# A change to a kernel

A Trainium2 kernel in Tile for eight cores. Each change is traced through the code before it is run; then its result is given, and at the end why.

## The inputs

From the reference program:

~~~python
D_MODEL = 1024
BATCH = 1
SEQ = 512
DEPTH = 2
N_A = DEPTH // 2
N_B = DEPTH - N_A
HG_HEADS = 8
HG_EXPAND = 128
HG_FDIM = HG_HEADS * HG_EXPAND
HG_HEAD_V = D_MODEL // HG_HEADS
HG_CHUNK = 64
DA_HEADS = 8
DA_HEAD_DIM = D_MODEL // (2 * DA_HEADS)
DA_V_DIM = 2 * DA_HEAD_DIM
DA_QDIM = DA_HEADS * 2 * DA_HEAD_DIM
DA_VDIM_TOTAL = DA_HEADS * DA_V_DIM
Q_BLOCK = 128
REL_BUCKETS = 32
REL_MAX_DIST = 128
D_FF = 2816
CONV_W = 3
EPS = 1e-6
kernel_name = 'yoco_hgrn2_diffattn_convffn'
_drawn_inputs = setup_float32
def setup_float32(seed: int = 0) -> dict:
    key = jax.random.key(0)
    ks = jax.random.split(key, 22)
    def nrm(k, shape, scale):
        return jax.random.normal(k, shape, jnp.float32) * scale
    def gain(k, shape):
        return 1.0 + nrm(k, shape, 0.02)
    D = D_MODEL
    return {
        'x': nrm(ks[0], (BATCH, SEQ, D), 1.0),
        'a_w_in': nrm(ks[1], (N_A, D, 3 * HG_FDIM + HG_HEADS * HG_HEAD_V), D ** -0.5),
        'a_w_out': nrm(ks[2], (N_A, HG_HEADS * HG_HEAD_V, D), (HG_HEADS * HG_HEAD_V) ** -0.5),
        'a_gnorm': gain(ks[3], (N_A, HG_HEADS * HG_HEAD_V)),
        'a_lb_logits': nrm(ks[4], (N_A + 1, HG_FDIM), 0.5),
        'b_w_q': nrm(ks[5], (N_B, D, DA_QDIM), D ** -0.5),
        'b_w_o': nrm(ks[6], (N_B, DA_VDIM_TOTAL, D), DA_VDIM_TOTAL ** -0.5),
        'b_lam_q1': nrm(ks[7], (N_B, DA_HEAD_DIM), 0.1),
        'b_lam_k1': nrm(ks[8], (N_B, DA_HEAD_DIM), 0.1),
        'b_lam_q2': nrm(ks[9], (N_B, DA_HEAD_DIM), 0.1),
        'b_lam_k2': nrm(ks[10], (N_B, DA_HEAD_DIM), 0.1),
        'b_subln': gain(ks[11], (N_B, DA_V_DIM)),
        'kv_norm': gain(ks[12], (D,)),
        'kv_w': nrm(ks[13], (D, DA_QDIM + DA_VDIM_TOTAL), D ** -0.5),
        'rel_table': nrm(ks[14], (REL_BUCKETS, DA_HEADS), 0.5),
        'norm_mix': gain(ks[15], (DEPTH, D)),
        'norm_ffn': gain(ks[16], (DEPTH, D)),
        'ffn_w_up': nrm(ks[17], (DEPTH, D, 2 * D_FF), D ** -0.5),
        'ffn_conv_w': nrm(ks[18], (DEPTH, CONV_W, 2 * D_FF), CONV_W ** -0.5),
        'ffn_conv_b': nrm(ks[19], (DEPTH, 2 * D_FF), 0.02),
        'ffn_w_down': nrm(ks[20], (DEPTH, D_FF, D), D_FF ** -0.5),
        'final_norm': gain(ks[21], (D,)),
    }
def setup_float32(seed=0):
    import zlib
    import numpy as np
    out = dict(_drawn_inputs(seed))
    spreads = {}
    factors = {'a_gnorm': 4.178,
     'b_lam_k1': 24.272,
     'b_lam_q2': 21.912,
     'b_lam_k2': 33.955,
     'b_subln': 24.53,
     'kv_norm': 4.083,
     'norm_ffn': 2.907,
     'final_norm': 7.537,
     'b_lam_q1': 8.0,
     'ffn_conv_b': 2.777}
    for name, (base, spread) in spreads.items():
        noise = np.random.default_rng([zlib.crc32(name.encode()), seed]).standard_normal(out[name].shape)
        drawn = base * np.exp(spread * noise) if base else spread * noise
        out[name] = __import__('jax').numpy.asarray(drawn.astype(out[name].dtype))
    for name, factor in factors.items():
        out[name] = (out[name] * factor).astype(out[name].dtype)
    return out
def setup_inputs():
    return {k: jnp.asarray(v).astype(jnp.bfloat16) for k, v in setup_float32(0).items()}
~~~

## The kernel

This version passes the check below.

~~~python
import math
import numpy as np
import ml_dtypes
from concourse import mybir
import concourse.bass as bass
BF = mybir.dt.bfloat16
F32 = mybir.dt.float32
HF = mybir.dt.float16
U8 = mybir.dt.uint8
ALU = mybir.AluOpType
AF = mybir.ActivationFunctionType
AX = mybir.AxisListType
EPS = 1e-6
GROUPS = [list(range(8))]
LAMBDA_INIT = 0.8 - 0.6 * math.exp(-0.3 * 1)
NEG = -1e30
MS = (128, 128, 96)
R8 = ("core_a", "core_b", "hbm")
def input_shard_spec():
    return {
        "a_gnorm": (None, R8),
        "a_lb_logits": (None, R8),
        "norm_ffn": (None, R8),
        "a_w_out": (None, None, R8),
        "b_w_q": (None, None, R8),
        "b_w_o": (None, None, R8),
        "ffn_w_down": (None, R8, None),
        "rel_table": (None, R8),
    }
def _bucket(n):
    n = max(n, 0)
    if n < 16:
        return n
    v = np.log(np.float32(max(n, 1)) / np.float32(16)) / np.float32(math.log(128 / 16))
    return min(16 + int(np.float32(v) * np.float32(16)), 31)
def _consts():
    eye = np.eye(128, dtype=np.float32)
    anti = eye[::-1].copy()
    s = np.arange(128)
    mask = ((s[:, None] <= s[None, :]) & (s[:, None] // 64 == s[None, :] // 64)).astype(np.uint8)
    onehot = np.zeros((33, 640), np.float32)
    for m in range(640):
        rel = 511 - m
        onehot[_bucket(rel) if rel >= 0 else 32, m] = 1.0
    fold = np.zeros((128, 256), np.float32)
    for p in range(128):
        fold[p, 7 + 8 * (p % 16)] = 1.0
    place = np.zeros((128, 1920), np.float32)
    place[:, 896:1024] = eye
    m4 = (s[:, None] // 4 == s[None, :] // 4).astype(np.float32)
    b = lambda a: a.astype(ml_dtypes.bfloat16)
    return dict(eye=b(eye), anti=b(anti), mask=mask, onehot=b(onehot), fold=b(fold), place=b(place), m4=m4)
def kernel(tc, ins, outs):
    nc = tc.nc
    V, A, P, T, SP = nc.vector, nc.scalar, nc.gpsimd, nc.tensor, nc.sync
    C = {k: nc.inline_tensor(v, name="kc_" + k) for k, v in _consts().items()}
    rk = nc.sync.partition_id()
    rkp = nc.gpsimd.partition_id()
    ds = bass.ds
    out_flat = outs[0][0].flatten()
    with (
        tc.sbuf_pool(name="w", bufs=1) as wp,
        tc.sbuf_pool(name="a", bufs=1) as ap_,
        tc.sbuf_pool(name="t", bufs=2) as tp,
        tc.tile_pool(name="dr", bufs=1, space=bass.MemoryType.DRAM) as dr,
        tc.tile_pool(name="psm", bufs=4, space=bass.MemoryType.PSUM) as psm,
        tc.tile_pool(name="pss", bufs=4, space=bass.MemoryType.PSUM) as pss,
    ):
        def mm():
            return psm.tile([128, 512], F32, name="mm", tag="mm")
        def sm():
            return pss.tile([128, 512], F32, name="sm", tag="sm")
        def smb():
            return pss.tile([128, 1024], BF, name="smb", tag="sm")
        xsb = wp.tile([128, 4, 1024], BF, name="xsb", tag="e0")
        xv = ins["x"][0].rearrange("(n p) d -> p n d", p=128)
        ident = wp.tile([128, 128], BF, name="ident")
        stg = wp.tile([24, 128], BF, name="stg")
        stb = wp.tile([6, 128], BF, name="stb")
        stc = wp.tile([16, 352], BF, name="stc")
        win = wp.tile([128, 4, 8, 128], BF, name="win", tag="e2")
        wiv = ins["a_w_in"][0].rearrange("(k p) (s f) -> p s k f", p=128, s=4)
        anti = wp.tile([128, 128], BF, name="anti")
        onehot = wp.tile([33, 640], BF, name="onehot")
        tab = wp.tile([33, 1], BF, name="tab")
        V.memset(tab[:], NEG)
        mask = wp.tile([128, 128], U8, name="mask")
        ones = wp.tile([128, 128], BF, name="ones")
        onesf = wp.tile([128, 256], F32, name="onesf")
        negh = wp.tile([128, 4], F32, name="negh")
        xc = wp.tile([128, 4, 128], BF, name="xc")
        cw = ins["ffn_conv_w"][:, :, :].rearrange("l t (g c) -> (l t g) c", g=2)
        cb = ins["ffn_conv_b"][:, :].rearrange("l (g c) -> (l g) c", g=2)
        lamv = wp.tile([128, 4, 64], BF, name="lamv")
        kvw = ins["kv_w"][:, :].rearrange("d (s c) -> s d c", s=2)
        def wtile(name, tag=None):
            return wp.tile([128, 8, 128], BF, name=name, tag=tag or name)
        def colw(t, src):
            SP.dma_start(out=t[:], in_=src.rearrange("(k p) c -> p k c", p=128))
        wout, wk, wq, wv, wo = wtile("wout", "e3"), wtile("wk"), wtile("wq"), wtile("wv"), wtile("wo")
        wup = [wp.tile([128, 2, 8, 352], BF, name=f"wup{l}") for l in range(2)]
        wdn = [wp.tile([128, 3, 1024], BF, name="wdn0"), None]
        def load_up(l):
            uv = ins["ffn_w_up"][l].rearrange("(k p) (g c) -> p g k c", p=128, g=2)
            for g in range(2):
                SP.dma_start(out=wup[l][:, g], in_=uv[:, g, :, ds(rk * 352, 352)])
        def load_dn(l):
            for j, m in enumerate(MS):
                SP.dma_start(out=wdn[l][0:m, j], in_=ins["ffn_w_down"][l][j * 128 : j * 128 + m, :])
        def load_in(s_):
            SP.dma_start(out=win[:, s_], in_=wiv[:, s_, :, ds(rk * 128, 128)])
        A.dma_start(out=stg[0:16, :], in_=ins["norm_mix"][:, :].rearrange("l (k p) -> (l k) p", p=128))
        A.dma_start(out=stg[16:24, :], in_=ins["kv_norm"][:].rearrange("(k p) -> k p", p=128))
        A.dma_start(out=stb[1:3, :], in_=ins["a_lb_logits"][:, :])
        A.dma_start(out=stb[0:1, :], in_=ins["a_gnorm"][:, :])
        P.dma_start(out=stc[0:12, :], in_=cw[:, ds(rkp * 352, 352)])
        P.dma_start(out=stc[12:16, :], in_=cb[:, ds(rkp * 352, 352)])
        P.dma_start(out=stb[3:4, :], in_=ins["b_subln"][:, :])
        P.dma_start(out=stb[4:6, :], in_=ins["norm_ffn"][:, :])
        identh = wp.tile([128, 128], HF, name="identh")
        P.memset(negh[:], -0.5)
        P.memset(ones[:], 1.0)
        P.memset(onesf[:], 1.0)
        SP.dma_start(out=ident[:], in_=C["eye"][:, :])
        with tc.manual_schedule(engines={mybir.EngineType.SP}):
            for n in range(2):
                SP.dma_start(out=xsb[:, n, :], in_=xv[:, n, :])
            load_in(1)
            for n in range(2, 4):
                SP.dma_start(out=xsb[:, n, :], in_=xv[:, n, :])
            load_in(0)
            load_in(2)
            SP.dma_start(out=mask[:], in_=C["mask"][:, :])
            load_in(3)
            SP.dma_start(out=xc[:], in_=xv[:, :, ds(rk * 128, 128)])
            colw(wout, ins["a_w_out"][0])
            load_up(0)
            load_dn(0)
            SP.dma_start(out=onehot[:], in_=C["onehot"][:, :])
            SP.dma_start(out=tab[0:32, :], in_=ins["rel_table"][:, :])
            SP.dma_start(out=anti[:], in_=C["anti"][:, :])
            for i, nm in enumerate(("b_lam_q1", "b_lam_k1", "b_lam_q2", "b_lam_k2")):
                SP.dma_start(out=lamv[:, i, :], in_=ins[nm][0:1, :].to_broadcast([128, 64]))
            colw(wk, kvw[0][:, ds(rk * 128, 128)])
            colw(wq, ins["b_w_q"][0])
            colw(wv, kvw[1][:, ds(rk * 128, 128)])
        fold = wp.tile([128, 256], BF, name="fold")
        m4 = wp.tile([128, 128], F32, name="m4")
        fgain = wp.tile([128, 256], BF, name="fgain")
        fg_src = ins["final_norm"][:].rearrange("(g c) -> g c", g=4)
        fg4 = wp.tile([4, 256], BF, name="fg4")
        sel4 = wp.tile([4, 128], BF, name="sel4")
        csel = nc.inline_tensor(
            (np.arange(4)[:, None] == (np.arange(128)[None, :] % 4)).astype(ml_dtypes.bfloat16), name="kc_sel4"
        )
        H2 = range(2)
        big = [[ap_.tile([128, 8, 256], HF, name=f"rx_{i}{h}") for h in H2] for i in range(5)]
        r_o, r_x1, r_y0, r_x2, r_o2 = big
        r_x3, r_f = r_x1, r_y0
        r_y1 = [t[:].rearrange("p (n g) c -> p n (g c)", n=2) for t in r_o]
        s_o, s_x1, s_x2, s_x3 = [[ap_.tile([128, 8, 2], F32, name=f"sx_{i}{h}") for h in H2] for i in range(4)]
        shared = [t for lst in (*big, s_o, s_x1, s_x2, s_x3) for t in lst]
        with tc.collective(replica_groups=GROUPS, shared_outs=[t[:] for t in shared], sems=24) as cc:
            free_sems = list(cc.sems)
            def xchg(dst, src, **pat):
                s = free_sems.pop(0)
                inc = cc.remote_dma_broadcast_einops(dst, src, remote_sem=s, **pat)
                cc.wait_inc(s, inc, acquire=[dst])
            def gather(dst, src):
                xchg(dst[:], src, repeat="R p f -> S p R f")
            def power(ss, n, dt=F32):
                r = tp.tile([128, n], dt, name=f"rs_r{n}", tag=f"rs_r{n}{dt}", bufs=4)
                P.tensor_tensor(r[:], ss, negh[:, 0:n], op=ALU.pow)
                return r
            def mean(ss, dim, n):
                t = tp.tile([128, n], F32, name=f"rs_t{n}", tag=f"rs_t{n}", bufs=3)
                V.tensor_scalar(t[:], ss, 1.0 / dim, EPS, op0=ALU.mult, op1=ALU.add)
                return t
            def bcast(r, n, name):
                ps = sm()
                for i in range(n):
                    T.matmul(ps[:, i * 128 : (i + 1) * 128], lhsT=r[:, i : i + 1].to_broadcast([128, 128]), rhs=ident[:], start=True, stop=True)
                rb = tp.tile([128, n * 128], F32, name=name, tag="rb", bufs=3)
                A.copy(rb[:], ps[:, 0 : n * 128])
                return rb
            def norm_a(recv, both=False):
                t = tp.tile([128, 2], F32, name="tot", tag="tot", bufs=3)
                V.reduce_sum(t[:], recv[:].rearrange("p r n -> p n r"), axis=AX.X)
                r = power(t[:], 2, HF)
                return r, (power(t[:], 2) if both else None)
            def send_ssq(dst, sq):
                ps = sm()
                for i in range(2):
                    T.matmul(ps[:, i : i + 1], lhsT=sq[:, i * 128 : (i + 1) * 128], rhs=ones[:, 0:1], start=True, stop=True)
                t = tp.tile([128, 2], F32, name="ssend", tag="ssend", bufs=4)
                V.tensor_scalar(t[:], ps[:, 0:2], 1.0 / 1024.0, EPS / 8.0, op0=ALU.mult, op1=ALU.add)
                gather(dst, t[:])
            vec = wp.tile([128, 128], F32, name="vec")
            col = lambda i: vec[:, i : i + 1]
            g0 = vec[:, 0:8]
            gn, subln = col(24), col(27)
            gf = [col(28), col(29)]
            vc = wp.tile([128, 3, 16], F32, name="vc")
            V.memset(vc[:], 0.0)
            convw = lambda l, j, t, g: vc[:, j, l * 6 + t * 2 + g : l * 6 + t * 2 + g + 1]
            convb = lambda l, j, g: vc[:, j, 12 + l * 2 + g : 13 + l * 2 + g]
            hT = wp.tile([128, 8, 512], HF, name="hT", tag="e1")
            ss0 = [tp.tile([128, 2], F32, name=f"ss0{h}", bufs=1) for h in H2]
            rst0, rb0 = [], []
            diag = {}
            ld = tp.tile([128, 1], F32, name="ld", bufs=1)
            lt = tp.tile([128, 1], F32, name="lt", bufs=1)
            la = wp.tile([128, 2], F32, name="la")
            lan = wp.tile([128, 1], F32, name="lan")
            scm = []
            for n in range(4):
                s_ = ap_.tile([128, 128], BF, name=f"scm{n}")
                P.memset(s_[:], 0.0)
                scm.append(s_)
            uu = {}
            for j in range(3):
                u = ap_.tile([128, 2, 514], HF, name=f"u{j}")
                P.memset(u[:, :, 0:2], 0.0)
                uu[0, j] = uu[1, j] = u
            qz = [[ap_.tile([128, 256], HF, name=f"qz{h}{c}") for c in range(2)] for h in H2]
            for h in H2:
                for c in range(2):
                    P.memset(qz[h][c][64 * (1 - c) : 64 * (1 - c) + 64, :], 0.0)
            for l in range(2):
                diag[l] = wp.tile([128, 18, 128], BF, name=f"diag{l}")
            def make_diag(l, j, eng):
                for g in range(2):
                    for t in range(3):
                        i = j * 6 + g * 3 + t
                        if eng == "P":
                            P.tensor_scalar(diag[l][:, i, :], ident[:], convw(l, j, t, g), None, op0=ALU.mult)
                        else:
                            A.activation(diag[l][:, i, :], ident[:], AF.Copy, scale=convw(l, j, t, g))
            def proj(seg, h):
                ps = mm()
                for k in range(8):
                    T.matmul(ps[:, 0:256], lhsT=win[:, seg, k, :], rhs=hT[:, k, h * 256 : (h + 1) * 256], start=(k == 0), stop=(k == 7))
                return ps
            pts = {}
            def x_t(n):
                pts[n] = smb()
                ptv = pts[n][:].rearrange("p (k t) -> p k t", k=8)
                for k in range(8):
                    T.transpose(ptv[:, k, :], xsb[:, n, k * 128 : (k + 1) * 128], ident[:])
            def x_e(n):
                ptv = pts[n][:].rearrange("p (k t) -> p k t", k=8)
                o_ = hT[:, :, n * 128 : (n + 1) * 128]
                V.tensor_tensor(o_[:, 0:5], ptv[:, 0:5], g0[:, 0:5].unsqueeze(2).to_broadcast([128, 5, 128]), op=ALU.mult)
                for k in range(5, 8):
                    A.activation(o_[:, k], ptv[:, k], AF.Copy, scale=g0[:, k : k + 1])
            def x_s(n):
                sc = ss0[n // 2][:, n % 2 : n % 2 + 1]
                jk = tp.tile([128, 1024], BF, name="junk", tag="junk")
                if n % 2:
                    V.scalar_tensor_tensor(jk[:], xsb[:, n], 1.0, xsb[:, n], op0=ALU.mult, op1=ALU.mult, accum_out=sc)
                else:
                    A.activation(jk[:], xsb[:, n], AF.Square, accum_out=sc)
            r0h = []
            def x_norm(h):
                t = mean(ss0[h][:], 1024.0, 2)
                r16 = power(t[:], 2, HF)
                rst0.append(power(t[:], 2))
                r0h.append(r16)
            th, kk, qs, eq, ek, vv, zq, zg, sgl = [], [], [], [], [], [], [], [], []
            bcum = ap_.tile([128, 512], F32, name="bcum")
            bv_ = bcum[:].rearrange("p (c t) -> p c t", t=64)
            gd = tp.tile([128, 8], F32, name="gd", bufs=1)
            G = wp.tile([128, 8], F32, name="G")
            dmid = []
            def gate_f(h):
                ps = proj(1, h)
                rb0.append(bcast(r0h[h], 2, f"rb0{h}"))
                z = tp.tile([128, 256], F32, name="zf", tag="z", bufs=4)
                V.tensor_tensor(z[:], ps[:, 0:256], rb0[h][:], op=ALU.mult)
                t = ap_.tile([128, 256], F32, name=f"th{h}")
                A.activation(t[:], z[:], AF.Tanh, scale=0.5)
                th.append(t)
            def gate_k(h):
                k_ = ap_.tile([128, 256], HF, name=f"kk{h}")
                V.tensor_scalar(k_[:], th[h][:], lan[:], la[:, 0:1], op0=ALU.mult, op1=ALU.add)
                kk.append(k_)
            def in_z(seg, h, lst):
                ps = proj(seg, h)
                z = ap_.tile([128, 256], F32, name=f"z{seg}{h}", tag=f"z{seg}{h}")
                V.tensor_tensor(z[:], ps[:, 0:256], rb0[h][:], op=ALU.mult)
                lst.append(z)
            def in_v(h):
                ps = mm()
                for n in range(2):
                    for k in range(8):
                        t0 = h * 256 + n * 128
                        T.matmul(ps[:, n * 128 : (n + 1) * 128], lhsT=hT[:, k, t0 : t0 + 128], rhs=win[:, 2, k, :], start=(k == 0), stop=(k == 7))
                for n in range(2):
                    v_ = ap_.tile([128, 128], HF, name=f"vv{h}{n}")
                    A.activation(v_[:], ps[:, n * 128 : (n + 1) * 128], AF.Copy, scale=rst0[h][:, n : n + 1])
                    vv.append(v_)
            lfs = []
            def decay_ln(h):
                lf = tp.tile([128, 256], F32, name="lf", tag="lf")
                A.activation(lf[:], th[h][:], AF.Ln, scale=la[:, 0:1], bias=la[:, 1:2])
                lfs.append(lf)
            def decay_sum(h):
                V.tensor_tensor_scan(
                    bcum[:, h * 256 : (h + 1) * 256], onesf[:], lfs[h][:],
                    0.0 if h == 0 else bcum[:, 255:256], op0=ALU.mult, op1=ALU.add,
                )
                d = tp.tile([128, 256], F32, name="dd", tag="dd")
                cs = slice(4 * h, 4 * h + 4)
                V.tensor_tensor(d[:].rearrange("p (c t) -> p c t", t=64), bv_[:, cs, :], bv_[:, cs, 31:32].to_broadcast([128, 4, 64]), op=ALU.subtract)
                V.tensor_scalar(d[:], d[:], 85.0, -85.0, op0=ALU.min, op1=ALU.max)
                dmid.append(d)
                a0, a1 = (0, 3) if h == 0 else (3, 7)
                V.tensor_tensor(gd[:, a0:a1], bv_[:, a0 + 1 : a1 + 1, 31], bv_[:, a0:a1, 31], op=ALU.subtract)
            def decay_exp(h):
                d = dmid[h]
                a0, a1 = (0, 3) if h == 0 else (3, 7)
                e2 = ap_.tile([128, 256], BF, name=f"ek{h}")
                A.activation(e2[:], d[:], AF.Exp, scale=-1.0)
                A.activation(G[:, a0:a1], gd[:, a0:a1], AF.Exp)
                e1 = ap_.tile([128, 256], BF, name=f"eq{h}")
                A.activation(e1[:], d[:], AF.Exp)
                eq.append(e1)
                ek.append(e2)
            def silu_q(h):
                q_ = ap_.tile([128, 256], HF, name=f"qs{h}")
                A.activation(q_[:], zq[h][:], AF.Silu)
                qs.append(q_)
            def silu_g(h):
                sg = ap_.tile([128, 256], HF, name=f"sgl{h}")
                A.activation(sg[:], zg[h][:], AF.Silu)
                sgl.append(sg)
            x0 = wp.tile([128, 512], F32, name="x0")
            xg0 = wp.tile([128, 512], F32, name="xg0")
            def own_x():
                pt = smb()
                for n in range(4):
                    T.transpose(pt[:, n * 128 : (n + 1) * 128], xc[:, n, :], ident[:])
                A.copy(x0[:], pt[:, 0:512])
                A.activation(xg0[:], pt[:, 0:512], AF.Copy, scale=gf[0])
            state = [None, None]
            qe, ke, hops, sbs, kts = {}, {}, {}, {}, {}
            def recur_k(h):
                ke[h] = tp.tile([128, 256], BF, name="ke", tag="ke")
                V.tensor_tensor(ke[h][:], kk[h][:], ek[h][:], op=ALU.mult)
                for n in range(2):
                    pk = smb()
                    T.transpose(pk[:, 0:128], ke[h][:, n * 128 : (n + 1) * 128], ident[:])
                    kt = kts[2 * h + n] = tp.tile([128, 128], BF, name="kt", tag="kt")
                    V.tensor_copy(kt[:], pk[:, 0:128])
            def recur_s(gnn):
                for c in range(2):
                    gc = 2 * gnn + c
                    if gc == 7:
                        continue
                    pkv = sm()
                    T.matmul(pkv[:, 0:128], lhsT=kts[gnn][c * 64 : c * 64 + 64, :], rhs=vv[gnn][c * 64 : c * 64 + 64, :], start=True, stop=True)
                    U = tp.tile([128, 128], F32, name="U", tag="U", bufs=3)
                    if gc == 0:
                        V.tensor_copy(U[:], pkv[:, 0:128])
                    else:
                        V.scalar_tensor_tensor(U[:], state[0][:], G[:, gc - 1 : gc], pkv[:, 0:128], op0=ALU.mult, op1=ALU.add)
                    state[0] = U
                    Sb = sbs[gc] = tp.tile([128, 128], BF, name="Sb", tag="Sb", bufs=7)
                    V.tensor_scalar_mul(Sb[:], U[:], G[:, gc : gc + 1])
            def recur_q(h):
                qe[h] = tp.tile([128, 256], BF, name="qe", tag="qe")
                V.tensor_tensor(qe[h][:], qs[h][:], eq[h][:], op=ALU.mult)
                hops[h] = mm()
                for n in range(2):
                    sl = slice(n * 128, (n + 1) * 128)
                    ps = sm()
                    T.matmul(ps[:, 0:128], lhsT=ke[h][:, sl], rhs=qe[h][:, sl], start=True, stop=True)
                    V.copy_predicated(scm[2 * h + n][:], mask[:], ps[:, 0:128])
            def recur_o(h):
                ops = hops[h]
                for n in range(2):
                    gnn = 2 * h + n
                    sl = slice(n * 128, (n + 1) * 128)
                    T.matmul(ops[:, sl], lhsT=vv[gnn][:], rhs=scm[gnn][:], start=True, stop=False)
                    for c in range(2):
                        gc = 2 * gnn + c
                        if gc > 0:
                            cs = slice(n * 128 + c * 64, n * 128 + c * 64 + 64)
                            T.matmul(ops[:, cs], lhsT=sbs[gc - 1][:], rhs=qe[h][:, cs], start=False, stop=(c == 1))
            def recur_out(h):
                sq = tp.tile([128, 256], BF, name="sq", tag="sq")
                A.activation(sq[:], hops[h][:, 0:256], AF.Square)
                og = ap_.tile([128, 256], HF, name=f"og{h}", tag=f"og{h}")
                V.scalar_tensor_tensor(og[:], hops[h][:, 0:256], gn, sgl[h][:], op0=ALU.mult, op1=ALU.mult)
                send_ssq(s_o[h], sq)
                gather(r_o[h], og[:])
            vecb = wp.tile([128, 24], F32, name="vecb")
            def foldw(w, c0):
                for k in range(0, 8, 2):
                    P.tensor_tensor(w[:, k : k + 2, :].bitcast(HF), w[:, k : k + 2, :], vecb[:, c0 + k : c0 + k + 2].unsqueeze(2).to_broadcast([128, 2, 128]), op=ALU.mult)
            x1 = [ap_.tile([128, 256], F32, name=f"x1{h}") for h in H2]
            rbo, xs1 = {}, {}
            def mix_norm(h):
                rbo[h] = norm_a(s_o[h])[0]
            def mix(h):
                ps = mm()
                for k in range(8):
                    T.matmul(ps[:, 0:256], lhsT=wout[:, k, :], rhs=r_o[h][:, k, :], start=(k == 0), stop=(k == 7))
                rb = bcast(rbo[h], 2, f"rbo{h}")
                t1 = tp.tile([128, 256], F32, name="t1", tag="t1")
                V.tensor_tensor(t1[:], ps[:, 0:256], rb[:], op=ALU.mult)
                V.tensor_tensor(x1[h][:], t1[:], x0[:, h * 256 : (h + 1) * 256], op=ALU.add)
                sq = tp.tile([128, 256], BF, name="sq", tag="sq")
                A.activation(sq[:], x1[h][:], AF.Square)
                xs = xs1[h] = ap_.tile([128, 256], HF, name=f"xs1{h}")
                V.scalar_tensor_tensor(xs[:], t1[:], gf[0], xg0[:, h * 256 : (h + 1) * 256], op0=ALU.mult, op1=ALU.add)
                gather(r_x1[h], xs[:])
                return lambda: send_ssq(s_x1[h], sq)
            rbf, hhs = {}, {}
            def ffn_norm(l, h, rs):
                rbf[l, h] = norm_a(rs)[0]
            ups = {}
            def up(l, h, j, g):
                m = MS[j]
                rx = (r_x1, r_x3)[l][h]
                if g == 0:
                    ups[j] = mm()
                psv = ups[j][:].rearrange("p (g t) -> p g t", g=2)
                for k in range(8):
                    T.matmul(psv[0:m, g, :], lhsT=wup[l][:, g, k, j * 128 : j * 128 + m], rhs=rx[:, k, :], start=(k == 0), stop=(k == 7))
                if g == 1 and j == 0:
                    rbf[l, h] = bcast(rbf[l, h], 2, f"rbf{l}{h}")
                if g == 1:
                    u, rb = uu[l, j], rbf[l, h]
                    V.tensor_tensor(u[0:m, :, 2 + h * 256 : 258 + h * 256], psv[0:m], rb[0:m].unsqueeze(1).to_broadcast([m, 2, 256]), op=ALU.mult)
            def conv(l, h, j):
                m, u = MS[j], uu[l, j]
                cp = sm()
                cpv = cp[:].rearrange("p (g t) -> p g t", g=2)
                for g in range(2):
                    for t in range(3):
                        T.matmul(cpv[0:m, g, :], lhsT=diag[l][0:m, j * 6 + g * 3 + t, 0:m], rhs=u[0:m, g, h * 256 + t : h * 256 + t + 256], start=(t == 0), stop=(t == 2))
                sg = tp.tile([128, 256], HF, name="sgf", tag="sgf", bufs=3)
                A.activation(sg[0:m], cpv[0:m, 0, :], AF.Silu, bias=convb(l, j, 0)[0:m])
                hj = ap_.tile([128, 256], HF, name=f"hh{l}{h}{j}", tag=f"hh{h}{j}")
                V.scalar_tensor_tensor(hj[0:m], cpv[0:m, 1, :], convb(l, j, 1)[0:m], sg[0:m], op0=ALU.add, op1=ALU.mult)
                hhs[l, h, j] = hj
            x2 = [ap_.tile([128, 256], F32, name=f"x2{h}") for h in H2]
            ysa = wp.tile([128, 2, 8, 256], HF, name="ysa", tag="e0")
            def down0(h):
                ys = ysa[:, h]
                for s2 in range(4):
                    ps = mm()
                    psv = ps[:].rearrange("p (g t) -> p g t", g=2)
                    for si in range(2):
                        for j, m in enumerate(MS):
                            c0 = (2 * s2 + si) * 128
                            T.matmul(psv[:, si, :], lhsT=wdn[0][0:m, j, c0 : c0 + 128], rhs=hhs[0, h, j][0:m], start=(j == 0), stop=(j == 2))
                    if s2 % 2:
                        V.tensor_copy(ys[:, 2 * s2 : 2 * s2 + 2, :], psv)
                    else:
                        A.copy(ys[:, 2 * s2 : 2 * s2 + 2, :], psv)
                xchg(r_y0[h][:], ys, rearrange="R p S f -> S p R f")
            bt = wp.tile([128, 512], BF, name="bt")
            brow = wp.tile([1, 640], BF, name="brow")
            nlam = wp.tile([128, 1], F32, name="nlam")
            sgain = wp.tile([128, 1], F32, name="sgain")
            def attn_params():
                for c0, w_ in ((0, 512), (512, 128)):
                    ps = sm()
                    T.matmul(ps[0:1, 0:w_], lhsT=tab[:], rhs=onehot[:, c0 : c0 + w_], start=True, stop=True)
                    V.tensor_copy(brow[:, c0 : c0 + w_], ps[0:1, 0:w_])
                bdr = dr.tile([1, 640], BF, name="bdr")
                A.dma_start(out=bdr[:], in_=brow[:])
                base = bdr[:]
                A.dma_start(out=bt[:], in_=bass.AP(tensor=base.tensor, offset=base.offset, ap=[[1, 128], [1, 512]]))
            def attn_lam():
                lp = tp.tile([128, 2, 64], F32, name="lp", bufs=1)
                lv4 = lamv[:].rearrange("p (a b) c -> p a b c", b=2)
                V.tensor_tensor(lp[:], lv4[:, :, 0, :], lv4[:, :, 1, :], op=ALU.mult)
                ls = tp.tile([128, 2], F32, name="ls", bufs=1)
                V.reduce_sum(ls[:], lp[:], axis=AX.X)
                le = tp.tile([128, 2], F32, name="le", bufs=1)
                A.activation(le[:], ls[:], AF.Exp)
                V.tensor_tensor(nlam[:], le[:, 1:2], le[:, 0:1], op=ALU.subtract)
                V.tensor_scalar(nlam[:], nlam[:], LAMBDA_INIT, 0.0, op0=ALU.subtract, op1=ALU.add)
                V.tensor_scalar(sgain[:], subln, 1.0 - LAMBDA_INIT, 0.0, op0=ALU.mult, op1=ALU.add)
            def sum0(h):
                ps = sm()
                for k in range(8):
                    T.matmul(ps[:, 0:256], lhsT=ident[:], rhs=r_y0[h][:, k, :], start=(k == 0), stop=(k == 7))
                xs = ap_.tile([128, 256], HF, name=f"xs2{h}")
                V.tensor_tensor(xs[:], ps[:, 0:256], x1[h][:], op=ALU.add)
                gather(r_x2[h], xs[:])
                V.tensor_tensor(x2[h][:], ps[:, 0:256], x1[h][:], op=ALU.add)
                sq = tp.tile([128, 256], BF, name="sq", tag="sq")
                A.activation(sq[:], x2[h][:], AF.Square)
                return lambda: send_ssq(s_x2[h], sq)
            kT = wp.tile([128, 512], HF, name="kT")
            av, ra = [], {}
            x3b, xg2 = {}, {}
            oraw, osq = {}, {}
            WKV = {}
            def attn_norm(h):
                ra[h] = norm_a(s_x2[h], True)
            def attn_in(h, mid=None):
                rx = r_x2[h]
                wk_, wq_, wv_ = [w[:].bitcast(HF) for w in (wk, wq, wv)]
                ps = mm()
                for k in range(8):
                    T.matmul(ps[:, 0:256], lhsT=wk_[:, k, :], rhs=rx[:, k, :], start=(k == 0), stop=(k == 7))
                for k in range(8):
                    T.matmul(ps[:, 256:512], lhsT=wq_[:, k, :], rhs=rx[:, k, :], start=(k == 0), stop=(k == 7))
                if mid:
                    mid()
                r16, r = ra[h]
                rb = bcast(r16, 2, f"rba{h}")
                for c in range(2):
                    pr = slice(64 * c, 64 * c + 64)
                    V.tensor_tensor(qz[h][c][pr, :], ps[pr, 256:512], rb[pr, :], op=ALU.mult)
                V.tensor_tensor(kT[:, h * 256 : (h + 1) * 256], ps[:, 0:256], rb[:], op=ALU.mult)
                ps = mm()
                for n in range(2):
                    for k in range(8):
                        T.matmul(ps[:, n * 128 : (n + 1) * 128], lhsT=rx[:, k, n * 128 : (n + 1) * 128], rhs=wv_[:, k, :], start=(k == 0), stop=(k == 7))
                for n in range(2):
                    v_ = ap_.tile([128, 128], BF, name=f"av{h}{n}")
                    A.activation(v_[:], ps[:, n * 128 : (n + 1) * 128], AF.Copy, scale=r[:, n : n + 1])
                    av.append(v_)
                osq[h] = tp.tile([128, 2], F32, name="oss", tag="oss")
            sav = {}
            def attn_s(h, n):
                i = 2 * h + n
                W = (i + 1) * 128
                sps = [mm(), mm()]
                mx = tp.tile([128, 2], F32, name="mx", tag="mx")
                l_ = tp.tile([128, 2], F32, name="l_", tag="l_")
                pe = []
                for c in range(2):
                    T.matmul(sps[c][:, 0:W], lhsT=anti[:], rhs=bt[:, 512 - W : 512], start=True, stop=False)
                    T.matmul(sps[c][:, 0:W], lhsT=qz[h][c][:, n * 128 : (n + 1) * 128], rhs=kT[:, 0:W], start=False, stop=True)
                    V.tensor_reduce(mx[:, c : c + 1], sps[c][:, 0:W], axis=AX.X, op=ALU.max, negate=True)
                    p_ = tp.tile([128, 512], BF, name=f"pe{c}", tag=f"pe{c}")
                    A.activation(p_[:, 0:W], sps[c][:, 0:W], AF.Exp, bias=mx[:, c : c + 1], accum_out=l_[:, c : c + 1])
                    pe.append(p_)
                sav[h, n] = (pe, l_)
            def attn_t(h, n):
                i = 2 * h + n
                W = (i + 1) * 128
                pe, l_ = sav[h, n]
                aT = []
                for c in range(2):
                    aps = smb()
                    for j in range(i + 1):
                        T.transpose(aps[:, j * 128 : (j + 1) * 128], pe[c][:, j * 128 : (j + 1) * 128], ident[:])
                    t = tp.tile([128, 512], BF, name="aT", tag=f"aT{c}")
                    if c:
                        A.copy(t[:, 0:W], aps[:, 0:W])
                    else:
                        V.tensor_copy(t[:, 0:W], aps[:, 0:W])
                    aT.append(t)
                rl = tp.tile([128, 2], F32, name="rl", tag="rl")
                V.reciprocal(rl[:], l_[:])
                V.tensor_tensor(rl[:, 1:2], rl[:, 1:2], nlam[:], op=ALU.mult)
                sav[h, n] = (aT, rl)
            def attn_v(h, n):
                i = 2 * h + n
                aT, rl = sav[h, n]
                ops = sm()
                for c in (1, 0):
                    for j in range(i + 1):
                        T.matmul(ops[:, c * 128 : (c + 1) * 128], lhsT=aT[c][:, j * 128 : (j + 1) * 128], rhs=av[j][:], start=(j == 0), stop=(j == i))
                o2 = tp.tile([128, 128], F32, name="o2", tag="o2")
                V.tensor_scalar_mul(o2[:], ops[:, 128:256], rl[:, 1:2])
                ob = tp.tile([128, 128], F32, name="ob", tag="ob", bufs=3)
                V.scalar_tensor_tensor(ob[:], ops[:, 0:128], rl[:, 0:1], o2[:], op0=ALU.mult, op1=ALU.add)
                jk = tp.tile([128, 128], BF, name="jk2", tag="jk2")
                A.activation(jk[:], ob[:], AF.Square, accum_out=osq[h][:, n : n + 1])
                oraw[h, n] = ob
            def attn_out(h):
                ro = power(mean(osq[h][:], 128.0, 2)[:], 2)
                og = ap_.tile([128, 256], HF, name=f"og2{h}")
                ps = pss.tile([128, 1024], HF, name="smh", tag="sm")
                for n in range(2):
                    on = tp.tile([128, 128], HF, name="on", tag="on")
                    V.tensor_scalar_mul(on[:], oraw[h, n][:], ro[:, n : n + 1])
                    T.transpose(ps[:, n * 128 : (n + 1) * 128], on[:], identh[:])
                A.activation(og[:], ps[:, 0:256], AF.Copy, scale=sgain[:])
                gather(r_o2[h], og[:])
            def attn_x(h):
                g2 = ap_.tile([128, 256], F32, name=f"xg2{h}", tag=f"z3{h}")
                A.activation(g2[:], x2[h][:], AF.Copy, scale=gf[1])
                xg2[h] = g2
            def attn_proj(h):
                ps = mm()
                for k in range(8):
                    T.matmul(ps[:, 0:256], lhsT=wo[:, k, :], rhs=r_o2[h][:, k, :], start=(k == 0), stop=(k == 7))
                xs = ap_.tile([128, 256], HF, name=f"xs3{h}")
                V.scalar_tensor_tensor(xs[:], ps[:, 0:256], gf[1], xg2[h][:], op0=ALU.mult, op1=ALU.add)
                gather(r_x3[h], xs[:])
                xb = ap_.tile([128, 256], HF, name=f"x3b{h}")
                V.tensor_tensor(xb[:], ps[:, 0:256], x2[h][:], op=ALU.add)
                x3b[h] = xb
                sq = tp.tile([128, 256], BF, name="sq", tag="sq")
                A.activation(sq[:], xb[:], AF.Square)
                return lambda: send_ssq(s_x3[h], sq)
            ysb = wp.tile([128, 2, 2, 1024], HF, name="ysb", tag="e1")
            def down1(h):
                ys = ysb[:, h]
                sel = lambda t, m, n: t[0:m, n::2]
                for n in range(2):
                    for c in range(2):
                        ps = mm()
                        cs = slice(c * 512, (c + 1) * 512)
                        T.matmul(ps[:], lhsT=sel(x3b[h], 128, n), rhs=place[:, cs], start=True, stop=False)
                        for j, m in enumerate(MS):
                            T.matmul(ps[:], lhsT=sel(hhs[1, h, j], m, n), rhs=wdn[1][0:m, j, cs], start=False, stop=(j == 2))
                        if c:
                            V.tensor_copy(ys[:, n, cs], ps[:])
                        else:
                            A.copy(ys[:, n, cs], ps[:])
                xchg(r_y1[h], ys, rearrange="R (S i) n c -> S (R i) n c")
            def final(h):
                ps = sm()
                for n in range(2):
                    for g in range(4):
                        o = 7 - (4 * n + g)
                        T.matmul(ps[:, 0:256], lhsT=fold[:, o : o + 128], rhs=r_y1[h][:, n, g * 256 : (g + 1) * 256], start=(n == 0 and g == 0), stop=(n == 1 and g == 3))
                jk = tp.tile([128, 256], BF, name="jk3", tag="jk3")
                fs = tp.tile([128, 1], F32, name="fs", tag="fs")
                A.activation(jk[:], ps[:, 0:256], AF.Square, accum_out=fs[:])
                p2 = sm()
                T.matmul(p2[:, 0:1], lhsT=m4[:], rhs=fs[:], start=True, stop=True)
                rf = power(mean(p2[:, 0:1], 1024.0, 1)[:], 1)
                fo = ap_.tile([128, 256], HF, name=f"fo{h}", tag=f"og{h}")
                V.scalar_tensor_tensor(fo[:].bitcast(BF), ps[:, 0:256], rf[:], fgain[:], op0=ALU.mult, op1=ALU.mult)
                gather(r_f[h], fo[:])
                SP.dma_start(
                    out=out_flat.rearrange("(h r p c) -> h p r c", h=2, r=8, p=128)[h], in_=r_f[h][:].bitcast(BF)
                )
            def conv_cols():
                vps = smb()
                for j, m in enumerate(MS):
                    T.transpose(vps[0:m, j * 32 : j * 32 + 16], stc[:, j * 128 : j * 128 + m], ident[0:16, 0:16])
                    V.tensor_copy(vc[0:m, j, :], vps[0:m, j * 32 : j * 32 + 16])
            def param_cols():
                vps = smb()
                T.transpose(vps[:, 0:24], stg[:], ident[0:24, 0:24])
                V.tensor_copy(vec[:, 0:24], vps[:, 0:24])
                P.tensor_copy(identh[:], ident[:])
            def param_cols2():
                vps = smb()
                T.transpose(vps[:, 0:6], stb[:], ident[0:6, 0:6])
                V.tensor_copy(vec[:, 24:30], vps[:, 0:6])
                V.tensor_tensor(ld[:], col(25), col(26), op=ALU.subtract)
                A.activation(lt[:], ld[:], AF.Tanh, scale=0.5)
                V.tensor_scalar(la[:, 0:1], lt[:], -0.25, 0.25, op0=ALU.mult, op1=ALU.add)
                V.tensor_scalar(la[:, 1:2], la[:, 0:1], -1.0, 1.0, op0=ALU.mult, op1=ALU.add)
                V.tensor_scalar(lan[:], la[:, 0:1], -1.0, 0.0, op0=ALU.mult, op1=ALU.add)
            def kv_gain():
                V.tensor_copy(vecb[:], vec[:, 0:24])
                V.tensor_scalar(vecb[:, 8:16], vecb[:, 8:16], 0.125, 0.0, op0=ALU.mult, op1=ALU.add)
            def late_loads():
                V.tensor_copy(wo[0:1, 0, 0:1], xs1[1][0:1, 0:1])
                colw(wo, ins["b_w_o"][0])
                load_up(1)
                load_dn(1)
                SP.dma_start(out=place[:], in_=C["place"][:, ds((7 - rk) * 128, 1024)])
                SP.dma_start(out=fold[:], in_=C["fold"][:, :])
                SP.dma_start(out=m4[:], in_=C["m4"][:, :])
                SP.dma_start(out=fg4[:], in_=fg_src)
                SP.dma_start(out=sel4[:], in_=csel[:, :])
            ET = mybir.EngineType
            with tc.manual_schedule(engines={ET.PE, ET.DVE, ET.Activation, ET.Pool, ET.SP}):
                param_cols()
                x_t(0)
                x_t(1)
                x_s(0)
                x_e(0)
                x_s(1)
                x_e(1)
                x_norm(0)
                x_t(2)
                x_t(3)
                x_s(2)
                x_e(2)
                x_e(3)
                x_s(3)
                x_norm(1)
                gate_f(0)
                gate_f(1)
                param_cols2()
                A.preload_act_table_set("natural_log_exp_and_others")
                decay_ln(0)
                gate_k(0)
                decay_sum(0)
                in_z(0, 0, zq)
                decay_ln(1)
                conv_cols()
                make_diag(0, 0, "P")
                make_diag(0, 1, "P")
                make_diag(0, 2, "P")
                in_z(0, 1, zq)
                gate_k(1)
                decay_exp(0)
                decay_sum(1)
                in_v(0)
                in_v(1)
                decay_exp(1)
                A.preload_act_table_set("silu_and_others")
                recur_k(0)
                in_z(3, 0, zg)
                silu_q(0)
                recur_s(0)
                in_z(3, 1, zg)
                silu_q(1)
                recur_s(1)
                silu_g(0)
                recur_q(0)
                silu_g(1)
                recur_o(0)
                recur_k(1)
                recur_s(2)
                recur_out(0)
                recur_q(1)
                recur_s(3)
                recur_o(1)
                recur_out(1)
                own_x()
                mix_norm(0)
                q0 = mix(0)
                q0()
                kv_gain()
                mix_norm(1)
                q1 = mix(1)
                up(0, 0, 0, 0)
                q1()
                ffn_norm(0, 0, s_x1[0])
                up(0, 0, 0, 1)
                ffn_norm(0, 1, s_x1[1])
                foldw(wk, 16)
                foldw(wq, 8)
                foldw(wv, 16)
                make_diag(1, 0, "P")
                place = wp.tile([128, 1024], BF, name="place", tag="e3")
                wdn[1] = wp.tile([128, 3, 1024], BF, name="wdn1", tag="e2")
                late_loads()
                up(0, 0, 1, 0)
                up(0, 0, 1, 1)
                conv(0, 0, 0)
                up(0, 0, 2, 0)
                up(0, 0, 2, 1)
                conv(0, 0, 1)
                up(0, 1, 0, 0)
                up(0, 1, 0, 1)
                conv(0, 0, 2)
                up(0, 1, 1, 0)
                down0(0)
                make_diag(1, 1, "P")
                up(0, 1, 1, 1)
                conv(0, 1, 0)
                attn_params()
                up(0, 1, 2, 0)
                up(0, 1, 2, 1)
                conv(0, 1, 1)
                q0 = sum0(0)
                conv(0, 1, 2)
                q0()
                make_diag(1, 2, "P")
                attn_norm(0)
                down0(1)
                A.preload_act_table_set("exp_and_others")
                attn_lam()
                attn_in(0)
                attn_x(0)
                attn_s(0, 0)
                attn_s(0, 1)
                attn_t(0, 0)
                q1 = sum0(1)
                attn_t(0, 1)
                q1()
                attn_v(0, 0)
                attn_v(0, 1)
                def mid():
                    attn_out(0)
                    attn_norm(1)
                attn_in(1, mid)
                attn_x(1)
                attn_s(1, 0)
                attn_s(1, 1)
                attn_t(1, 0)
                q0 = attn_proj(0)
                attn_t(1, 1)
                A.preload_act_table_set("silu_and_others")
                q0()
                attn_v(1, 0)
                attn_v(1, 1)
                ffn_norm(1, 0, s_x3[0])
                ps = sm()
                T.matmul(ps[:, 0:256], lhsT=sel4[:], rhs=fg4[:], start=True, stop=True)
                V.tensor_copy(fgain[:], ps[:, 0:256])
                up(1, 0, 0, 0)
                attn_out(1)
                up(1, 0, 0, 1)
                up(1, 0, 1, 0)
                up(1, 0, 1, 1)
                q1 = attn_proj(1)
                conv(1, 0, 0)
                q1()
                up(1, 0, 2, 0)
                up(1, 0, 2, 1)
                conv(1, 0, 1)
                ffn_norm(1, 1, s_x3[1])
                up(1, 1, 0, 0)
                conv(1, 0, 2)
                up(1, 1, 0, 1)
                down1(0)
                up(1, 1, 1, 0)
                up(1, 1, 1, 1)
                conv(1, 1, 0)
                up(1, 1, 2, 0)
                up(1, 1, 2, 1)
                conv(1, 1, 1)
                conv(1, 1, 2)
                final(0)
                down1(1)
                final(1)
~~~

## The check

Each version is built for the chip and then run in the instruction-level simulator with its race detector on. The run must end, and the outputs must be finite and agree with the reference within bounds. A version can fail by a data race, a semaphore race, a deadlock, NaN or inf, wrong values, a read of memory that it has not written, or a refusal by the build. The simulator fills memory that was never written with NaN and refuses most reads of bytes that still belong to an earlier tile. Tile gives a tile its slot at its first write; tiles of one tag take their slots in the order in which the code first writes them, while other ready work may be reordered; a deadlock over slots is found when the kernel is built.

## Change 1, to the kernel above

~~~diff
--- before.py
+++ after.py
@@ -141,9 +141,6 @@
             SP.dma_start(out=anti[:], in_=C["anti"][:, :])
             for i, nm in enumerate(("b_lam_q1", "b_lam_k1", "b_lam_q2", "b_lam_k2")):
                 SP.dma_start(out=lamv[:, i, :], in_=ins[nm][0:1, :].to_broadcast([128, 64]))
-            colw(wk, kvw[0][:, ds(rk * 128, 128)])
-            colw(wq, ins["b_w_q"][0])
-            colw(wv, kvw[1][:, ds(rk * 128, 128)])
         fold = wp.tile([128, 256], BF, name="fold")
         m4 = wp.tile([128, 128], F32, name="m4")
         fgain = wp.tile([128, 256], BF, name="fgain")
@@ -295,6 +292,10 @@
                     for k in range(8):
                         t0 = h * 256 + n * 128
                         T.matmul(ps[:, n * 128 : (n + 1) * 128], lhsT=hT[:, k, t0 : t0 + 128], rhs=win[:, 2, k, :], start=(k == 0), stop=(k == 7))
+                vps_[h] = ps
+            vps_ = {}
+            def out_v(h):
+                ps = vps_[h]
                 for n in range(2):
                     v_ = ap_.tile([128, 128], HF, name=f"vv{h}{n}")
                     A.activation(v_[:], ps[:, n * 128 : (n + 1) * 128], AF.Copy, scale=rst0[h][:, n : n + 1])
@@ -641,8 +642,9 @@
             def conv_cols():
                 vps = smb()
                 for j, m in enumerate(MS):
-                    T.transpose(vps[0:m, j * 32 : j * 32 + 16], stc[:, j * 128 : j * 128 + m], ident[0:16, 0:16])
-                    V.tensor_copy(vc[0:m, j, :], vps[0:m, j * 32 : j * 32 + 16])
+                    T.transpose(vps[0:m, j * 16 : j * 16 + 16], stc[:, j * 128 : j * 128 + m], ident[0:16, 0:16])
+                V.tensor_copy(vc[:, 0:2, :].rearrange("p j c -> p (j c)"), vps[:, 0:32])
+                V.tensor_copy(vc[0:96, 2, :], vps[0:96, 32:48])
             def param_cols():
                 vps = smb()
                 T.transpose(vps[:, 0:24], stg[:], ident[0:24, 0:24])
@@ -661,7 +663,10 @@
                 V.tensor_copy(vecb[:], vec[:, 0:24])
                 V.tensor_scalar(vecb[:, 8:16], vecb[:, 8:16], 0.125, 0.0, op0=ALU.mult, op1=ALU.add)
             def late_loads():
-                V.tensor_copy(wo[0:1, 0, 0:1], xs1[1][0:1, 0:1])
+                V.tensor_copy(wk[0:1, 0, 0:1], xs1[1][0:1, 0:1])
+                colw(wk, kvw[0][:, ds(rk * 128, 128)])
+                colw(wq, ins["b_w_q"][0])
+                colw(wv, kvw[1][:, ds(rk * 128, 128)])
                 colw(wo, ins["b_w_o"][0])
                 load_up(1)
                 load_dn(1)
@@ -684,46 +689,48 @@
                 x_t(3)
                 x_s(2)
                 x_e(2)
+                x_s(3)
                 x_e(3)
-                x_s(3)
                 x_norm(1)
                 gate_f(0)
                 gate_f(1)
                 param_cols2()
                 A.preload_act_table_set("natural_log_exp_and_others")
-                decay_ln(0)
-                gate_k(0)
-                decay_sum(0)
                 in_z(0, 0, zq)
-                decay_ln(1)
                 conv_cols()
                 make_diag(0, 0, "P")
                 make_diag(0, 1, "P")
                 make_diag(0, 2, "P")
+                gate_k(0)
                 in_z(0, 1, zq)
                 gate_k(1)
+                decay_ln(0)
+                decay_sum(0)
+                decay_ln(1)
+                in_v(0)
+                decay_sum(1)
                 decay_exp(0)
-                decay_sum(1)
-                in_v(0)
                 in_v(1)
                 decay_exp(1)
                 A.preload_act_table_set("silu_and_others")
+                out_v(0)
                 recur_k(0)
                 in_z(3, 0, zg)
                 silu_q(0)
                 recur_s(0)
                 in_z(3, 1, zg)
-                silu_q(1)
                 recur_s(1)
                 silu_g(0)
                 recur_q(0)
-                silu_g(1)
+                silu_q(1)
+                out_v(1)
                 recur_o(0)
+                recur_out(0)
                 recur_k(1)
                 recur_s(2)
-                recur_out(0)
                 recur_q(1)
                 recur_s(3)
+                silu_g(1)
                 recur_o(1)
                 recur_out(1)
                 own_x()
@@ -738,13 +745,13 @@
                 ffn_norm(0, 0, s_x1[0])
                 up(0, 0, 0, 1)
                 ffn_norm(0, 1, s_x1[1])
+                place = wp.tile([128, 1024], BF, name="place", tag="e3")
+                wdn[1] = wp.tile([128, 3, 1024], BF, name="wdn1", tag="e2")
+                late_loads()
                 foldw(wk, 16)
                 foldw(wq, 8)
                 foldw(wv, 16)
                 make_diag(1, 0, "P")
-                place = wp.tile([128, 1024], BF, name="place", tag="e3")
-                wdn[1] = wp.tile([128, 3, 1024], BF, name="wdn1", tag="e2")
-                late_loads()
                 up(0, 0, 1, 0)
                 up(0, 0, 1, 1)
                 conv(0, 0, 0)
~~~

### Trace

1. Hunks in order.
   - The SP loads of `wk`, `wq`, `wv` leave the first manual block.
   - `in_v` keeps its matmuls and stores `vps_[h] = ps`. A new `out_v(h)` holds the two Activation copies into `vv{h}{n}`; PSUM tag "mm" is involved.
   - `conv_cols` packs three transposes at column stride 16 instead of 32, and two copies fill `vc`; tag "sm".
   - `late_loads` gates on `wk` instead of `wo` and loads `wk`, `wq`, `wv` first.
   - The call order changes for `x_s(3)`/`x_e(3)`, `gate_k`, `decay_*`, `silu_*`, `recur_out(0)`.
   - `place`, `wdn[1]` and `late_loads()` move ahead of the three `foldw` calls.

2. Who writes `wk`, `wq`, `wv` before their first read? The readers are `foldw` on Pool and then `attn_in`. `foldw` used to precede `late_loads()`; the same diff moves `late_loads()` above it. Trace order is now the DVE copy into `wk[0:1, 0, 0:1]`, three `colw` DMAs, then `foldw`. The DVE-to-DMA overwrite and the DMA-to-Pool read are ordinary tile dependencies. The DMA covers all of [128, 8, 128], including the gated element. The gate reads `xs1[1]`, stored by `mix(1)`, which is traced earlier. `vecb` comes from `kv_gain()`, also earlier. All bytes have a writer.

3. `wo` has lost its gate: is anything unsafe? `wo` has a private tag and no earlier user, and its reader `attn_proj` comes after the load. The gate only delayed issue. `place` (tag e3) must wait for `wout`, last read by the PE in `mix(1)`. `wdn[1]` (tag e2) must wait for `win`, last read in `in_z(3, 1)`. Both readers are traced earlier, so the slot waits can be met.

4. Can Pool and SP now block each other? Pool reaches `foldw(wk, 16)` and waits for the SP load. SP waits for the DVE copy. DVE waits for `xs1[1]`, whose inputs are `r_o[1]`, `s_o[1]` and `x0`. The gathers for those are in `recur_out(1)`, ahead of everything here. Pool's earlier powers in `ffn_norm(0, 0)` and `ffn_norm(0, 1)` need `s_x1`, sent by `q0()` and `q1()`, both traced before. The engine that issues the remote broadcasts is not printed, but every send needed comes earlier in trace order on any engine. Every wait points backward, and every core runs the same order, so no cycle forms between cores.

5. PSUM tag "mm", four slots, with `in_v` results held longer. First writes run: `gate_f(0)` s0, `gate_f(1)` s1, `in_z(0,0)` s2, `in_z(0,1)` s3, `in_v(0)` s0, `in_v(1)` s1, `in_z(3,0)` s2, `in_z(3,1)` s3, then `hops[0]` and `hops[1]`.
   - `hops[0]` needs a free slot; `out_v(0)`, traced before `recur_q(0)`, releases that of `in_v(0)`.
   - `hops[1]` needs a free slot; `out_v(1)`, traced before `recur_q(1)`, releases that of `in_v(1)`.
   - On Activation, `out_v(0)` follows `decay_exp(1)`, which needs only DVE sums already queued. `out_v(1)` follows `silu_q(1)`, which needs `zq[1]` from `in_z(0, 1)`.
   
   No slot waits on an instruction behind it.

6. Is `vv` indexed right? `out_v(0)` appends entries 0 and 1 before `recur_s(0)` reads `vv[0]`. `out_v(1)` appends 2 and 3 after `recur_s(1)` and before `recur_s(2)` reads `vv[2]`. `recur_o(0)` reads only 0 and 1. The scale `rst0[h]` is an F32 `power` tile with four buffers, and the next F32 pair is allocated in `attn_norm(0)`, so it is live. `vps_` is bound before any call of `in_v`.

7. `conv_cols` bounds. The transposes fill columns 0–15, 16–31 (128 partitions each) and 32–47 (96 partitions). The merged copy reads `vps[:, 0:32]`, all written, and writes the contiguous 32 elements of `vc[:, 0:2, :]`. The last copy reads `vps[0:96, 32:48]`. Partitions 96–127 of `vc[:, 2, :]` keep the zeros of `V.memset(vc[:], 0.0)`, which the `make_diag` scalars read. Could packing damage neighbours? The Trainium skill's PSUM page says a 2-byte transpose writes pairs as aligned words and zeroes a half-word only for an odd count. Here the counts are 16 and the starts 0, 32 and 64 bytes. `first_mm` clears bits, not data, and nothing accumulates.

8. Decay order. `decay_ln(0)`, `decay_sum(0)`, `decay_ln(1)`, `decay_sum(1)`, `decay_exp(0)`, `decay_exp(1)`: `lf` and `dd` have two buffers each, for two uses. The second scan starts from `bcum[:, 255:256]`, written by the first. `decay_exp(0)` reads `gd[:, 0:3]`, while `decay_sum(1)` writes `gd[:, 3:7]`. `G` entries 0–2 exist before `recur_s(0)` and 3–6 before `recur_s(1)`. `gate_k` reads `th`, `lan`, `la`, ready from `gate_f` and `param_cols2`.

9. Recurrence order. `recur_q(0)` reads `qs[0]`; `silu_q(1)` appends `qs[1]` before `recur_q(1)`. `recur_out(0)` uses `sgl[0]` and `hops[0]` after `recur_o(0)`; `silu_g(1)` precedes `recur_out(1)`. Tag `kt` has two buffers: `recur_k(1)` reuses them after the readers in `recur_s(0)` and `recur_s(1)`. `recur_o(1)` needs `sbs` 3 to 6, made by `recur_s(1)` to `recur_s(3)`. Semaphores pop in the same order, `recur_out(0)` before `recur_out(1)`.

10. Activation tables: Ln and Exp stay between the log-exp and silu preloads. `out_v` uses Copy under the silu set, and the Trainium skill's ScalarE page says copy is filler in every set.

11. `x_s(3)` ahead of `x_e(3)` only swaps independent work on DVE, plus the Activation part of `x_e(3)`. `x_norm(1)` still follows both halves of `ss0[1]`, and the `junk` order is unchanged.

12. No fault was found. The riskiest new access is Pool's in-place `foldw(wk, 16)` on freshly loaded weights, closed by `colw(wk, kvw[0][:, ds(rk * 128, 128)])` now traced before it. Next is the longer hold of the `in_v` banks, closed by `out_v(1)` ahead of `recur_q(1)`. The forecast is that the version passes.

Verdict before the run: it passes the check (chance of passing: 91 in 100).

### Result

The version passed the check.

## Why change 1 passed

A near version read memory that it had not written, or went out of bounds:

~~~text
concourse.bass_interp.WorkerFailure: Worker process crashed during simulation: 4 (exit code 1), 5 (exit code 1)
Worker 4 raised RuntimeError: Attempt to read data for sbuf tensor wk_132 (id: 22) accessed memory that's uninitialized
(The other workers' errors are in this exception's `raised`, and on stderr.)
~~~

From that version to this one:

~~~diff
--- before.py
+++ after.py
@@ -746,11 +746,11 @@
                 up(0, 0, 0, 1)
                 ffn_norm(0, 1, s_x1[1])
+                place = wp.tile([128, 1024], BF, name="place", tag="e3")
+                wdn[1] = wp.tile([128, 3, 1024], BF, name="wdn1", tag="e2")
+                late_loads()
                 foldw(wk, 16)
                 foldw(wq, 8)
                 foldw(wv, 16)
                 make_diag(1, 0, "P")
-                place = wp.tile([128, 1024], BF, name="place", tag="e3")
-                wdn[1] = wp.tile([128, 3, 1024], BF, name="wdn1", tag="e2")
-                late_loads()
                 up(0, 0, 1, 0)
                 up(0, 0, 1, 1)
~~~

The riskiest place is the folding of gains into `wk`, `wq` and `wv`. `foldw` reads and rewrites each tile in place on Pool. The early SP block no longer loads these tiles. Their only loads are the three `colw` calls in `late_loads()`, led by `V.tensor_copy(wk[0:1, 0, 0:1], xs1[1][0:1, 0:1])`, which writes a single element.

`late_loads()` stands before `foldw(wk, 16)`. Tile takes dependencies from the order in which the code issues accesses, so `foldw` waits for the DMA as a read after a write. That DMA covers all of [128, 8, 128].

The near version differs only in this order: `foldw(wk, 16)` came before `late_loads()`. No earlier instruction had written `wk`, and a later load cannot become the source of an earlier read. The message, "sbuf tensor wk_132 (id: 22) accessed memory that's uninitialized", names the tile. The reader is likely the first `P.tensor_tensor` of `foldw(wk, 16)`, since the message does not name the instruction. `wq` and `wv` had the same fault there, not run to that point.

The rule, that never-written memory is NaN-filled and its read refused, comes from the stated check and the message. The original kernel also had `foldw` before `late_loads()`, but its early `colw(wk, ...)`, `colw(wq, ...)` and `colw(wv, ...)` protected it.

The trace in hindsight. The forecast was right. Step 2 decided it: it listed the writers of `wk`, `wq` and `wv` in trace order and found the three loads ahead of `foldw`; step 12 named the same access as the riskiest.

One detail of step 4 is false: `xs1[1]` is built from `xg0`, not `x0`, as `V.scalar_tensor_tensor(xs[:], t1[:], gf[0], xg0[:, h * 256 : (h + 1) * 256], op0=ALU.mult, op1=ALU.add)` shows. `own_x()` writes both tiles before `mix(1)`, so the conclusion of step 4 stands.

The result settles the doubts of steps 4 and 5 for this build and simulation: no cycle through the moved gate, and none from holding the `in_v` banks until `out_v`. Step 4 noted that the engine issuing the broadcasts is not printed, and rested instead on every send coming earlier in the code. The packed `vc` copies of step 7 gave values within the check's bounds. A chip run of this version is not run.

To carry over. When a tile's load moves into a later helper, list every reader of that tile and check that the helper is called before the first one, in-place rewrites included. A load issued after a read in the code does not supply that read.
